# A change to a kernel

A Trainium2 kernel in raw Bass. Each change is traced through the code before it is run; then its result is given, and at the end why.

## The inputs

From the reference program:

~~~python
D_MODEL = 1024
BATCH = 1
SEQ = 512
DEPTH = 2
N_MIXERS = 2
HEAD_DIM = 128
N_MAIN_HEADS = 12
N_MEM_HEADS = 4
N_MEM = 256
INNER = (N_MAIN_HEADS + N_MEM_HEADS) * HEAD_DIM
MAIN_W = N_MAIN_HEADS * HEAD_DIM
MEM_W = N_MEM_HEADS * HEAD_DIM
RET_KEY_DIM = HEAD_DIM // 2
BLOCK_Q = 128
RET_CHUNK = 128
ROPE_BASE = 10000.0
EPS = 1e-6
NEG = -1e30
FOX_IN = 3 * MAIN_W + N_MAIN_HEADS + MEM_W + INNER
RET_IN = 2 * N_MAIN_HEADS * RET_KEY_DIM + MAIN_W + MEM_W + INNER
N_FOX = len(range(0, DEPTH, N_MIXERS))
N_RET = len(range(1, DEPTH, N_MIXERS))
DEPTH_2 = 1
GRID_W = 64
CTX_LEN = 256
D_HYENA = 512
D_GLA = D_MODEL - D_HYENA
GLA_HEADS = 4
GLA_DK = D_GLA // 2
GLA_DV = D_GLA
GLA_HEAD_DK = GLA_DK // GLA_HEADS
GLA_HEAD_DV = GLA_DV // GLA_HEADS
GATE_RANK = 16
GATE_NORMALIZER = 16.0
GLA_CHUNK = 64
SHORT_CONV = 3
FILTER_EMB = 33
FILTER_BANDS = (FILTER_EMB - 1) // 2
FILTER_HIDDEN = 64
FAST_DECAY_PCT = 0.3
SLOW_DECAY_PCT = 1.5
DECAY_TARGET = 1e-2
D_FF = 4 * D_MODEL
def setup_inputs(seed=0):
    out = dict(first_inputs(seed))
    for name, value in second_inputs(seed + 1).items():
        if name != "x":
            out[name + "_2"] = value
    return out
def setup_inputs(seed=0):
    import zlib
    import numpy as np
    out = dict(_drawn_inputs(seed))
    spreads = {}
    factors = {'mem_norm_g': 8.0,
     'ctx_2': 3.322,
     'c_ctx_2': 4.573,
     'conv_b_2': 4.389,
     'gk_w_fwd_2': 3.048,
     'gk_b_fwd_2': 8.0,
     'gk_w_bwd_2': 4.036,
     'gk_b_bwd_2': 8.0,
     'gla_norm_2': 8.0,
     'norm_mlp_2': 3.795}
    for name, (base, spread) in spreads.items():
        noise = np.random.default_rng([zlib.crc32(name.encode()), seed]).standard_normal(out[name].shape)
        drawn = base * np.exp(spread * noise) if base else spread * noise
        out[name] = __import__('jax').numpy.asarray(drawn.astype(out[name].dtype))
    for name, factor in factors.items():
        out[name] = (out[name] * factor).astype(out[name].dtype)
    return out
~~~

## The kernel

This version passes the check below. Parts that the changes do not touch are left out, as marked.

~~~python
import math
from contextlib import ExitStack
import numpy as np
import concourse.bass as bass
from concourse import mybir
ALU = mybir.AluOpType
ACT = mybir.ActivationFunctionType
AX = mybir.AxisListType
F32 = mybir.dt.float32
F32R = mybir.dt.float32r
BF16 = mybir.dt.bfloat16
U32 = mybir.dt.uint32
# ... lines 13 to 117 left out
    def also(self, *name):
        self.marks.at[name] = self, self.n
    def last(self):
        return self, self.n
# ... lines 122 to 124 left out
    def wait_ge(self, *marks):
        for m in marks:
            if m and self.seen.get(m[0], 0) < m[1]:
                self.seen[m[0]] = m[1]
                self.eng.wait_ge(m[0].sem, m[1])
class Tally:
    def wait_ge(self, *a):
        pass
    def then_inc(self, *a):
        pass
# ... lines 135 to 187 left out
def build(nc, a, out, stack):
    done = Marks()
# ... lines 190 to 196 left out
    by_pe, by_dve, by_act, by_pool = (signal(n) for n in ("tensor_done", "vector_done", "scalar_done", "gpsimd_done"))
# ... lines 198 to 217 left out
    vm = [at("vm0", [128, 2, T], 112), at("vm1", [128, 2, T], 160)]
# ... lines 219 to 240 left out
    ACC = at("ACC", [128, T], C0 + 24)
    ACC2 = at("ACC2", [128, T], C0 + 22)
    MX = at("MX", [128, 8, 256], 148)
# ... lines 244 to 250 left out
    Sc, PT = at("Sc", [128, 1280], C0 + 16), at("PT", [128, 1280], C0 + 21)
# ... lines 252 to 261 left out
    PT2 = [PT, at("PTodd", [128, 1280], 156)]
# ... lines 263 to 349 left out
    def temp(*name):
        return (T1, T2)[turns[name] % 2]
    def temp_free(*name):
        return done("temp", turns[name] - 2) if turns[name] > 2 else None
    def tensor(pe):
# ... lines 355 to 370 left out
        def features(tag, xh, xl, kts, first, last, banks, u, hi=nothing, lo=nothing, by_k=False, hooks=None, kh=0, keep=False):
# ... lines 372 to 465 left out
        def scales(tag, acc, n):
            pe.wait_ge(done("squared", tag), done("ones"), *free[6])
# ... lines 468 to 474 left out
        def mem_keys(l, j, b, beside=None):
            for kh in range(2):
                u = feed.take()
                w = halves_of(u, 4)
                for nt in range(2):
                    o, c = bank[b][:, 256 * nt:256 * nt + 256], slice(128 * nt, 128 * nt + 128)
                    for k in range(4):
                        kk = 4 * kh + k
                        s0 = kh == 0 and k == 0
                        pe.wait_ge(done("high", u), done("h", "mem", kk), *(free[b] if s0 else ()))
                        mm(o, w[0][:, k, c], MH[:, kk, :], s0 and nt == 0, False)
                        pe.wait_ge(done("l", "mem", kk))
# ... lines 487 to 495 left out
        def mem_values(l, j, b):
            for kh in range(2):
                tokens(("vm", l, j), MH, ML, 2, kh, (b,), feed.take(), lambda k: done("l", "mem", k))
# ... lines 499 to 516 left out
        def mem_attend(l, h):
            pe.wait_ge(done("kept", ("vm", l, h // 2), 0), *free[5])
            for j in range(2):
                pe.wait_ge(done("m pt", l, h, j))
                e = mm(bank[5], vm[l][:, j, 128 * h:128 * h + 128], PT[:, T * j:T * j + T], j == 0, j == 1)
# ... lines 522 to 533 left out
        scales("mem", ACC2, 256)
# ... lines 535 to 585 left out
        def fox_attend(h):
# ... lines 587 to 594 left out
            mm(bank[5][:, 384:T], Vt[:, 3, c], PT[:, 896:1024], False, False)
# ... lines 596 to 678 left out
        def ret_sum(h):
            pe.wait_ge(done("r squared", h), done("ones"), *free[6])
# ... lines 681 to 736 left out
        pe.wait_ge(done("squared", "x2"), *free[6])
        mm(bank[6], ones[:, :], ACC[:, :], True, True).then_inc(*by_pe("sum", "x2"))
        free[6] = (done("sum kept", "x2"),)
        pe.wait_ge(done("squared", "x2 gf"), *free[7])
        mm(bank[7], ones[:, :], ACC2[:, :], True, True).then_inc(*by_pe("sum", "x2 gf"))
# ... lines 742 to 773 left out
        pe.wait_ge(done("squared", "ctx"), *free[4])
# ... lines 775 to 898 left out
        def gla_sum(i, banks):
            for h in range(2):
                k = 4 + 2 * i + h
                pe.wait_ge(done("g squared", i, h), *free[banks[h]])
# ... lines 903 to 949 left out
        def first_scale():
            pe.wait_ge(done("squared", "x3"), *free[6])
            mm(bank[6], ones[:, :], ACC[:, :], True, False)
            pe.wait_ge(done("last square", "x3"))
            mm(bank[6], ones[:, :], temp("last", "x3")[:, :], False, True).then_inc(*by_pe("sum", "x3"))
            by_pe.also("temp", turns["last", "x3"])
# ... lines 956 to 1013 left out
        for src, mark, last in ((ACC, done("squared", "x5"), False), (temp("last", "x5"), None, True)):
            pe.wait_ge(mark)
            for t in range(4):
                if last:
                    pe.wait_ge(done("last square half", t // 2))
# ... lines 1019 to 1027 left out
    def vector(dve):
        eng = dve.eng
        tt, ts = eng.tensor_tensor, eng.tensor_scalar
# ... lines 1031 to 1035 left out
        def turn(*name):
            count[0] += 1
            turns[name] = count[0]
            return temp(*name)
        def temp_used(*name):
            by_dve.also("temp", turns[name])
# ... lines 1042 to 1085 left out
        def add_square(tag, k, n, first=False, last=False, acc=ACC, free=None):
            q = turn("square", tag, k)
            dve.wait_ge(done("square", tag, k), free if first else now["acc", tag])
            if first:
                i = eng.tensor_copy(acc[:, 0:n], q[:, 0:n])
            else:
                i = tt(acc[:, 0:n], acc[:, 0:n], q[:, 0:n], ALU.add)
            i.then_inc(*by_dve())
            now["acc", tag] = by_dve.last()
            temp_used("square", tag, k)
            if last:
                by_dve.also("squared", tag)
        def scaled_low(tag, k, src, g, xh, xl):
            dve.wait_ge(done("h", tag, k))
            stt(xl[:, k, :], src[:, k, :], g, xh[:, k, :].bitcast(F32), ALU.mult, ALU.subtract).then_inc(*by_dve("l", tag, k))
        def store_q(tag, j, scale, rx):
            dve.wait_ge(done("unit", tag, j), done("scale", rx), now["q read"])
            stt(Qt[:, j, :], bank[j], -QSCALE, scale[:, :], ALU.mult, ALU.mult).then_inc(*by_dve("q", tag, j))
            by_dve.also("kept", tag, j)
        def gate_in(tag, j, dst, scale, rx):
            t = turn("gate", tag, j)
            dve.wait_ge(done("unit", tag, j), done("scale", rx), now["z read"])
            tt(dst, bank[j], scale[:, :], ALU.mult).then_inc(*by_dve("kept", tag, j))
            dve.wait_ge(done("tanh", tag, j))
            stt(dst, t[:, :], 1.0, dst, ALU.add, ALU.mult).then_inc(*by_dve("gated", tag, j))
            temp_used("gate", tag, j)
        def gate_plain(tag, j, b, dst):
            t = turn("gate", tag, j)
            dve.wait_ge(done("tanh", tag, j), *wide)
            stt(dst, t[:, :], 1.0, bank[b], ALU.add, ALU.mult).then_inc(*by_dve("gated", tag, j))
            by_dve.also("kept", tag, j)
            temp_used("gate", tag, j)
        def mem_begin(l, h):
            for i in (1, 3):
                dve.wait_ge(done("m scored", l, h, i))
                dve.wait_ge(now["nmx free"])
                eng.tensor_reduce(nmx[:, i - 1:i + 1], bank[2 + i // 2].rearrange("p (i m) -> p i m", i=2), AX.X,
                                  ALU.min).then_inc(*by_dve("m least", l, h))
            now["q read"] = done("m scored", l, h, 3)
            now["nmx free"] = done("m exp", l, h, 3)
        def mem_end(l, h):
            dve.wait_ge(done("m exp", l, h, 3))
            eng.reciprocal(rs[:, 0:4], sm[:, 0:4]).then_inc(*by_dve("m recip", l, h))
            dve.wait_ge(by_dve.last())
            for i in range(4):
                ts(S4[:, i, :], S4[:, i, :], rs[:, i:i + 1], None, ALU.mult).then_inc(*by_dve())
            by_dve.also("m probs", l, h)
        def mem_scores(l, h):
            mem_begin(l, h)
            mem_end(l, h)
        def mem_turn(l, h):
            dve.wait_ge(done("m turned", l, h, 1), now["pt read"])
            eng.tensor_copy(PT[:, T:2 * T], bank[7]).then_inc(*by_dve("m pt", l, h, 1))
        def finish(l, tile, out, gate, gated, b):
            t = turn("out", l, tile)
            dve.wait_ge(out, gated)
            dve.wait_ge(temp_free("out", l, tile))
            stt(t[:, :], bank[b], 0.5, gate, ALU.mult, ALU.mult).then_inc(*by_dve("z used", l, tile))
            now["z read"] = by_dve.last()
            if low_by_dve(l, tile):
                dve.wait_ge(done("h", "o", l, tile), now["z read"])
                tt(OL[:, tile, :], t[:, :], OH[:, tile, :].bitcast(F32), ALU.subtract).then_inc(*by_dve("l", "o", l, tile))
                temp_used("out", l, tile)
        def mem_attend(l, h):
            now["pt read"] = done("m out", l, h)
            tag = ("zm", 2 * l + h // 2)
            finish(l, 12 + h, done("m out", l, h), Zt[:, h % 2, :], done("gated", tag, h % 2), 5)
        def mem_keep(l, j, b):
            dve.wait_ge(done("unit", ("km", l, j), 0), done("scale", "mem"))
            tt(km[l][:, 2 * j:2 * j + 2, :], bank[b].rearrange("p (n t) -> p n t", n=2),
               RM[:, 0:1, :].to_broadcast([128, 2, 256]), ALU.mult).then_inc(*by_dve("kept", ("km", l, j), 0))
        eng.memset(eps[:, 0:1], 1e-6).then_inc(*by_dve())
        eng.memset(one, 1.0).then_inc(*by_dve("eps"))
        eng.memset(Z0[:, :], 0.0).then_inc(*by_dve("zeros"))
        feed.split_next()
        for k in range(8):
            scaled_low("x0", k, X, P("g0", k), HH, HL)
        dve.wait_ge(done("consts"))
        eng.tensor_copy(onesr[:, :], onesf[:, :]).then_inc(*by_dve("ones"))
        feed.split_next()
        feed.take()
        for k in range(8):
            add_square("x0", k, T, k == 0, k == 7)
# ... lines 1169 to 1176 stand in the diff
        feed.unit()
        dve.wait_ge(done("unit", "forget", 0), done("scale", "x0"))
        tt(CT[:, :], bank[4], R[:, :], ALU.mult).then_inc(*by_dve("kept", "forget", 0))
        dve.wait_ge(done("gate abs"))
        ts(CT[:, :], CT[:, :], P("bf"), 0.0, ALU.add, ALU.min).then_inc(*by_dve("gate min"))
        gate_min = by_dve.last()
        mem_keep(0, 0, 2)
        mem_keep(0, 1, 3)
        for n, d in (("c", small["sc"]), ("cc", small["scc"])):
            dve.wait_ge(done("silu", n))
            ts(d[:, :], d[:, :], 1.0, 0.5, ALU.add, ALU.mult).then_inc(*by_dve())
            dve.wait_ge(by_dve.last())
            tt(d[:, :], d[:, :], P(n, 0, 8), ALU.mult).then_inc(*by_dve())
            silu.append(by_dve.last())
        eng.tensor_copy(mask[:, :], maskf[:, :]).then_inc(*by_dve("masks"))
        feed.unit()
        for j in range(2):
            gate_in(("zm", 0), j, Zt[:, j, :], R, "x0")
        mem_begin(0, 0)
        feed.unit()
        mem_end(0, 0)
        dve.wait_ge(done("gate log"), gate_min)
        tt(CB[:, :], CT[:, :], CB[:, :], ALU.subtract).then_inc(*by_dve())
        dve.wait_ge(by_dve.last())
        eng.tensor_tensor_scan(CT[:, :], ones[:, 0:1].to_broadcast([128, T]), CB[:, :], 0.0, ALU.mult,
                               ALU.add).then_inc(*by_dve("gates summed"))
        feed.unit()
        mem_turn(0, 0)
        mem_scores(0, 1)
        feed.unit()
        mem_keep(1, 0, 6)
        mem_attend(0, 0)
        feed.unit()
        for j in range(2):
            store_q(("qm", 1), j, R, "x0")
        mem_turn(0, 1)
        mem_scores(0, 2)
        feed.unit()
        mem_keep(1, 1, 6)
        mem_attend(0, 1)
        feed.unit()
        feed.unit()
        for j in range(2):
            gate_in(("zm", 1), j, Zt[:, j, :], R, "x0")
        mem_turn(0, 2)
        mem_scores(0, 3)
        feed.unit()
        mem_attend(0, 2)
        dve.wait_ge(done("gates turned"))
        eng.tensor_copy(cq, bank[6].rearrange("p (i c) -> p i c", i=4)[:, :, 0:12]).then_inc(*by_dve("cq"))
        ts(CT[:, :], CT[:, :], -1.0, None, ALU.mult).then_inc(*by_dve("sums"))
        def fox_begin(h):
            for i in (3, 2, 0, 1):
                b, n = BK_Q[i], 128 * (i + 1)
                s = Sc[:, OFF_S[i]:OFF_S[i] + n]
                dve.wait_ge(done("f scored", h, 0 if i == 2 else i), done("cb", h), done("cq"), now["s read"])
                o = OFF_Q[i]
                if i:
                    stt(s[:, 0:n - 128], bank[b][:, o:o + n - 128], cq[:, i, h:h + 1], CB[:, 0:n - 128], ALU.subtract,
                        ALU.subtract).then_inc(*by_dve())
                dve.wait_ge(done("masked", h))
                stt(s[:, n - 128:n], bank[b][:, o + n - 128:o + n], cq[:, i, h:h + 1], CM[:, n - 128:n], ALU.subtract,
                    ALU.subtract).then_inc(*by_dve("f shifted", h, i))
                dve.wait_ge(by_dve.last(), now["nmx free"])
                eng.tensor_reduce(nmx[:, i:i + 1], s, AX.X, ALU.min).then_inc(*by_dve("f least", h, i))
            now["nmx free"] = done("f exp", h, 1)
            now["q read"] = done("f scored", h, 1)
        def fox_end(h):
            dve.wait_ge(done("f exp", h, 1))
            eng.reciprocal(rs[:, 0:4], sm[:, 0:4]).then_inc(*by_dve("f recip", h))
            dve.wait_ge(by_dve.last())
            for i in (3, 2, 0, 1):
                s = Sc[:, OFF_S[i]:OFF_S[i] + 128 * (i + 1)]
                ts(s, s, rs[:, i:i + 1], None, ALU.mult).then_inc(*by_dve())
            by_dve.also("f probs", h)
        def fox_scores(h):
            fox_begin(h)
            fox_end(h)
        def fox_turn(h):
            dve.wait_ge(now["pt read"])
# ... lines 1257 to 1298 left out
        def project_out(l, steps):
# ... lines 1300 to 1307 left out
            def squares(t):
                add_square(tag, t, T, t == 0, t == 7, free=free)
                if l == 1:
                    add_square("x2 gf", t, T, t == 0, t == 7, ACC2)
# ... lines 1312 to 1353 left out
        def rotate(p):
            read = done("r scored", p - 1, 2, 1) if p else done("m scored", 1, 3, 3)
            t = turn("rotate q", p)
            dve.wait_ge(done("kept", ("rqk", p), 0), turned, temp_free("rotate q", p))
# ... lines 1358 to 1365 left out
            dve.wait_ge(temp_free("rotate k", p))
# ... lines 1367 to 1397 left out
        def ret_square(h):
            dve.wait_ge(done("r square", h))
            tt(OL[:, h, :], SQ[:, :], OH[:, h, :].bitcast(F32), ALU.subtract).then_inc(*by_dve("r squared", h))
# ... lines 1401 to 1435 left out
        def filter_taps(t):
# ... lines 1437 to 1447 left out
            for d in range(2):
                add_square("taps", (t, d), T, t + d == 0, False, EN)
# ... lines 1450 to 1485 left out
        def normed(tag, src, gain, scale, n, bias, xh, xl):
            def low(k):
                t = temp("normed", tag, k)
# ... lines 1489 to 1492 left out
            for k in range(8):
                t = turn("normed", tag, k)
                dve.wait_ge(temp_free("normed", tag, k))
# ... lines 1496 to 1502 left out
        dve.wait_ge(done("scale", "x2"), temp_free("second scale"))
# ... lines 1504 to 1548 left out
        for k in range(8):
            add_square("ctx", k, 256, k == 0, k == 7, free=done("sum", "x2"))
# ... lines 1551 to 1673 left out
        def gla_square(i, h):
            k, t = 4 + 2 * i + h, turn("g square", i, h)
            dve.wait_ge(done("g square", i, h))
            tt(YL[:, k, :], t[:, :], YH[:, k, :].bitcast(F32), ALU.subtract).then_inc(*by_dve("g squared", i, h))
            temp_used("g square", i, h)
        def gla_norm(i, h, banks):
# ... lines 1680 to 1684 left out
            dve.wait_ge(by_dve.last(), temp_free("g out", i, h))
            stt(t[:, :], bank[4 + h], 0.5, RH[h][:, :], ALU.mult, ALU.mult).then_inc(*by_dve("g out", i, h))
        def gla_low(i, h):
            k, t = 4 + 2 * i + h, temp("g out", i, h)
# ... lines 1689 to 1744 left out
        def out2_keep(n):
            for j in range(2):
# ... lines 1747 to 1751 left out
                else:
                    add_square("x3", t, T, t == 0, t == 6, free=done("sum", "ctx"))
# ... lines 1754 to 1784 left out
        def square(g, k, t):
# ... lines 1786 to 1828 left out
        def up(u):
# ... lines 1830 to 1839 left out
            for j in range(2):
                k = 2 * (u % 2) + j
                t = turn("hidden", g, k)
                square(g, k, t)
                if made[0] % 3 == 0:
                    temp_used("hidden", g, k)
            if u == 1:
                for j in range(2):
                    square(g, j, E[j])
                x_whole(0)
        def down(g, n):
            for j in range(2):
# ... lines 1852 to 1863 left out
                if g == 7:
                    add_square("x5", t, T, t == 0, t == 6, free=done("sum", "x3"))
# ... lines 1866 to 1879 left out
    def scalar(act):
# ... lines 1881 to 1903 left out
        def square(tag, k, src, n, *marks, scale=1.0):
            q = temp("square", tag, k)
            act.wait_ge(*marks, temp_free("square", tag, k))
            fn(q[:, 0:n], src, ACT.Square, scale=scale).then_inc(*by_act("square", tag, k))
        def last_square(tag, src, mark):
            q = temp("last", tag)
            act.wait_ge(mark, temp_free("last", tag))
            fn(q[:, :], src, ACT.Square).then_inc(*by_act("last square", tag))
# ... lines 1912 to 1928 left out
        def tanh_kept(tag, j, dst):
            t = temp("gate", tag, j)
            act.wait_ge(done("kept", tag, j), temp_free("gate", tag, j))
            fn(t[:, :], dst, ACT.Tanh, scale=0.5).then_inc(*by_act("tanh", tag, j))
        def tanh_bank(tag, j, b):
            t = temp("gate", tag, j)
            act.wait_ge(done("unit", tag, j), temp_free("gate", tag, j))
# ... lines 1936 to 1942 left out
        def mem_turn(l, h):
            act.wait_ge(done("m turned", l, h, 0), now["pt read"])
            copy(PT[:, 0:T], bank[4]).then_inc(*by_act("m pt", l, h, 0))
            now["s read"] = done("m turned", l, h, 1)
        def finish(l, tile):
            t = temp("out", l, tile)
# ... lines 1949 to 1953 left out
        def mem_values(l, j, b):
            feed.unit()
            act.wait_ge(done("unit", ("vm", l, j), 0), done("scale col", "mem"))
            for t in range(2):
                fn(vm[l][:, t, 256 * j:256 * j + 256], bank[b][:, 256 * t:256 * t + 256], ACT.Copy,
                   scale=rcol[:, t:t + 1]).then_inc(*by_act("kept", ("vm", l, j), 0))
# ... lines 1960 to 1964 left out
        for k in range(8):
            square("x0", k, X[:, k, :], T, done("x in", k // 2))
        for k in range(8):
            scaled_high("mem", k, MX, P("gm", k), MH, done("mem in", k // 4))
# ... lines 1969 to 1971 left out
        scales("mem", 256, RM[:, 0, :], 0)
# ... lines 1973 to 2010 left out
        def fox_turn(h):
# ... lines 2012 to 2015 left out
            copy(PT[:, 896:1024], bank[3][:, 384:512]).then_inc(*by_act("f pt", h, 3))
# ... lines 2017 to 2053 left out
        def project_out(l, steps):
            tag = ("x1", "x2")[l]
            def squares(n, j):
                t, m = 2 * n + j, done("kept", ("out", l, n), j)
                square(tag, t, X[:, t, :], T, m, now["pt read"])
                if l == 1:
                    square("x2 gf", t, X[:, t, :], T, m, scale=P("gf", t))
# ... lines 2061 to 2094 left out
        def ret_square(h):
# ... lines 2096 to 2098 left out
            copy(OH[:, h, :], SQ[:, :]).then_inc(*by_act("r square", h))
            now["sq free"] = done("r squared", h)
# ... lines 2101 to 2148 left out
        def filter_taps(t):
            act.wait_ge(done("del"), done("decayed", t - 1, 1) if t else done("layer", 2))
            fn(FZ[:, :], DEL[:, :], ACT.Exp, scale=P("nt", t)).then_inc(*by_act("window", t))
            for d, y in enumerate((FA, A1)):
                square("taps", (t, d), y[:, :], T, done("taps made", t))
# ... lines 2154 to 2184 left out
        def normed_high(tag, n, bias, xh):
            for k in range(8):
                t = temp("normed", tag, k)
# ... lines 2188 to 2192 left out
        fn(R2[:, :], temp("second scale")[:, :], ACT.Ln, scale=1.0 / 1024, bias=eps[:, 0:1]).then_inc(*by_act())
        by_act.also("temp", turns["second scale",])
# ... lines 2195 to 2205 left out
        for half in range(2):
# ... lines 2207 to 2215 left out
            for j in range(2):
                c = 2 * half + j
                conv(("hv", half), j, j, 8 + c, temp("conv", c)[:, :], temp_free("conv", c))
        for k in range(8):
            square("ctx", k, CX[:, k, :], 256, done("cx"))
# ... lines 2221 to 2237 left out
        def hyena_out(c):
            t = temp("hyena", c)
            act.wait_ge(done("inverse", c), done("filter scale"), temp_free("hyena", c))
# ... lines 2241 to 2254 left out
        def both_gates(d):
            tiles = [temp("decay", d, n) for n in range(2)] + [T3]
            for n, b in enumerate((2, 3, 7)):
                act.wait_ge(done("gate", d, n), temp_free("decay", d, n) if n < 2 else done("lg", 0, 2) if d else None)
# ... lines 2259 to 2293 left out
        def gla_square(i, h):
            k, t = 4 + 2 * i + h, temp("g square", i, h)
            act.wait_ge(done("across", 1) if i else done("within", 0, 1, h), temp_free("g square", i, h))
            fn(t[:, :], bank[4 + h], ACT.Square).then_inc(*by_act())
            act.wait_ge(by_act.last())
            copy(YH[:, k, :], t[:, :]).then_inc(*by_act("g square", i, h))
# ... lines 2300 to 2306 left out
        def gla_norm(i, h):
            k, t = 4 + 2 * i + h, temp("g out", i, h)
# ... lines 2309 to 2344 left out
        def out2_keep(n):
            for j in range(2):
# ... lines 2347 to 2349 left out
                else:
                    square("x3", t, X[:, t, :], T, m)
# ... lines 2352 to 2379 left out
        def up(u):
            feed.unit()
            g = u // 2
            if u >= SEVEN:
                act.wait_ge(done("seven", u, 1, 0), done("kept", ("up", u - 1), 0) if u > SEVEN else done("x sums", 1))
                copy(PS[:, 0, :], bank[2][:, 256:512]).then_inc(*by_act("first product", u))
                for j in (1, 0):
                    k = 2 * (u % 2) + j
                    act.wait_ge(done("seven summed", u, j), temp_free("hidden", g, k))
                    fn(temp("hidden", g, k)[:, :].rearrange("p (a c) -> p a c", a=2), of_seven(j), ACT.Relu).then_inc(*by_act("relu", g, k))
                for k in (2 * (u % 2) + 1, 2 * (u % 2)):
                    high(g, k, temp("hidden", g, k))
                return
            if u > 1:
                x_sums_high(u - 2)
            for j in range(2):
                k = 2 * (u % 2) + j
                t = temp("hidden", g, k)
                act.wait_ge(done("unit", ("up", u), j), temp_free("hidden", g, k))
                fn(t[:, :], bank[j + (2 if u == 1 else 4)], ACT.Relu).then_inc(*by_act("relu", g, k))
                by_act.also("kept", ("up", u), j)
                high(g, k, t)
            if u == 1:
                for j in range(2):
                    high(g, j, E[j])
        def down(g, n):
            if (g, n) == (7, 0):
                fn(sm[:, 0:1], one, ACT.Sqrt).then_inc(*by_act())
            feed.take()
            for j in range(2):
                t, m = 2 * n + j, done("kept", ("down", g, n), j)
                if g == 7 and t == 7:
                    q = temp("last", "x5")
                    act.wait_ge(temp_free("last", "x5"))
                    for h in range(2):
                        c = slice(256 * h, 256 * h + 256)
                        act.wait_ge(done("last tile", h))
                        fn(q[:, c], X[:, t, c], ACT.Square).then_inc(*by_act("last square half", h))
                elif g == 7:
                    square("x5", t, X[:, t, :], T, m)
                if g == 7:
                    act.wait_ge(m, done("seven", 15, 1, 3))
                    fn(XG[:, t, :], X[:, t, :], ACT.Copy, scale=P("gfin", t)).then_inc(*by_act("weighted", t))
        for step in FF[1:]:
            (up if step[0] == "up" else down)(*step[1:])
        act.wait_ge(done("sum col", "x5"))
        fn(col[:, 0:4], bank[6][:, 0:4], ACT.Sqrt, scale=1.0 / 1024, bias=eps[:, 0:1]).then_inc(*by_act("root"))
        by_act.also("sums read")
        act.wait_ge(done("root inverse"))
        for half in range(2):
            for t in (0, 2):
                act.wait_ge(done("turned out", t, half))
                fn(XT[:, t, 512 * half:512 * half + 512], bank[END_BANKS[half][t]], ACT.Copy,
                   scale=col[:, 4 + t:5 + t]).then_inc(*by_act("final", t, half))
    def gpsimd(pool):
        tt = pool.eng.tensor_tensor
        def split(i, u):
            if u not in DVE_LOW and u not in S_AT:
                q = u % NW
                pool.wait_ge(done("high", u))
                if PLAN[i][0] == "g":
                    w = gate_columns(u)
                    tt(w[:, :, 32:64], gate_rows(i), w[:, :, 0:32].bitcast(F32), ALU.subtract).then_inc(*by_pool("low", u))
                    by_pool.also("raw free", i)
                    return
                tt(wl[:, q, :], raw[:, i % NRAW, :], wh[:, q, :].bitcast(F32), ALU.subtract).then_inc(*by_pool("low", u))
                by_pool.also("raw free", i)
            if PLAN[i][0] == "s":
                v = S_AT[u]
                pool.wait_ge(done("sums high", u))
                tt(SL_[:, v % NS, :], WS[:, v % 2, :], SH_[:, v % NS, :].bitcast(F32), ALU.subtract).then_inc(*by_pool("sums low", u))
        feed = Feed(split)
        def finish(l, tile):
            if not low_by_dve(l, tile):
                t = temp("out", l, tile)
                pool.wait_ge(done("h", "o", l, tile), done("z used", l, tile))
                tt(OL[:, tile, :], t[:, :], OH[:, tile, :].bitcast(F32), ALU.subtract).then_inc(*by_pool("l", "o", l, tile))
                by_pool.also("temp", turns["out", l, tile])
        def units(n):
            for _ in range(n):
                feed.unit()
        feed.split_next()
        feed.split_next()
# ... lines 2463 to 2471 stand in the diff
        finish(0, 13)
        units(3)
        finish(0, 14)
        def mask_sums(h):
            pool.wait_ge(done("cb", h), done("masks"), done("f shifted", h - 1, 1) if h else done("sums kept"))
            tt(CM[:, :].rearrange("p (i m) -> p i m", i=4), CB[:, :].rearrange("p (i m) -> p i m", i=4),
               mask[:, :].rearrange("p (i m) -> p i m", i=1).to_broadcast([128, 4, 128]), ALU.add).then_inc(*by_pool("masked", h))
        mask_sums(0)
        for p in range(6):
            units(1)
            for j in range(2):
                pool.wait_ge(done("k high", p, j), done("kept", ("fk", p), j))
                tt(KL[:, j, :], Kt[:, j, :], KH[:, j, :].bitcast(F32), ALU.subtract).then_inc(*by_pool("k low", p, j))
            units(1)
            for j in range(2):
                pool.wait_ge(done("q high", p, j), done("kept", ("fq", p), j))
                tt(QL[:, j, :], Qt[:, j, :], QH[:, j, :].bitcast(F32), ALU.subtract).then_inc(*by_pool("q low", p, j))
            finish(0, 2 * p - 1 if p else 15)
            mask_sums(2 * p + 1)
            units(2)
            finish(0, 2 * p)
            if p < 5:
                mask_sums(2 * p + 2)
        for i in range(16):
            feed.take()
            if i == 1:
                finish(0, 11)
        units(2)
        feed.unit(lambda: finish(1, 12))
        feed.unit(lambda: finish(1, 13))
        finish(1, 14)
        def weighted_low(h):
            pool.wait_ge(done("r ph", h), done("r pt", h, 2))
            tt(RPL[h % 2][:, :], PT2[h % 2][:, 0:1152], RPH[h % 2][:, :].bitcast(F32), ALU.subtract).then_inc(*by_pool("r pl", h))
        for p in range(6):
            feed.unit((lambda: finish(1, 2 * p - 2)) if p else None)
            if not p:
                finish(1, 15)
            feed.unit()
            if p:
                finish(1, 2 * p - 1)
            feed.unit(lambda: weighted_low(2 * p))
            weighted_low(2 * p + 1)
        for i in range(16):
            feed.take()
            if i < 2:
                finish(1, 10 + i)
        feed.split_next()
        units(5)
        tm = [0]
        def product(ft):
            for n, op in ((2, ALU.add), (3, ALU.add), (0, ALU.subtract), (1, ALU.subtract)):
                y, a, b = Y[:, 4 * ft + n, :], TM[(tm[0] + 1) % 4][:, :], TM[(tm[0] + 2) % 4][:, :]
                tm[0] += 3
                if n % 2:
                    pool.wait_ge(done("times", ft, n, 1))
                    tt(y, y, a, ALU.add).then_inc(*by_pool("y half", ft, n))
                pool.wait_ge(done("times summed", ft, n), done("y half", ft, n))
                tt(y, y, b, op).then_inc(*by_pool("y made", ft, n))
                if ft or n < 2:
                    by_pool.also("y", ft, n)
        product(0)
        units(1)
        feed.split_next()
        product(1)
        units(2)
        for c in (1, 2):
            t = temp("hyena", c)
            pool.wait_ge(done("h", "y", c), done("hyena", c))
            tt(YL[:, c, :], t[:, :], YH[:, c, :].bitcast(F32), ALU.subtract).then_inc(*by_pool("l", "y", c))
            by_pool.also("temp", turns["hyena", c])
        feed.take()
        units(2)
        def gla_scale(i):
            for d in range(2):
                x = EM[EM_TURN["decays", i, d]]
                pool.wait_ge(done("em", i, d), done("kept", ("gk", 0), i))
                tt(KI[i][d][:, :], kT[:, i, :], x[:, :], ALU.mult).then_inc(*by_pool("ki", i, d))
        def zero_scores(i, mark):
            pool.wait_ge(mark)
            for d in range(2):
                for h in range(2):
                    pool.eng.memset(AT[i][d][h][:, :], 0.0).then_inc(*by_pool("zeroed", i))
# ... lines 2555 to 2565 left out
        def low(g, k, t):
            made[0] += 1
            if made[0] % 3 or g >= SEVEN // 2:
                pool.wait_ge(done("h", "f", g, k), done("f", g, k))
                tt(FLO[g % 2][:, k, :], t[:, :], FHI[g % 2][:, k, :].bitcast(F32), ALU.subtract).then_inc(*by_pool("l", "f", g, k))
                return True
        def up(u):
            feed.unit()
            g = u // 2
            for k in (1, 0) if u >= SEVEN else (0, 1):
                k += 2 * (u % 2)
                if low(g, k, temp("hidden", g, k)):
                    by_pool.also("temp", turns["hidden", g, k])
# ... lines 2579 to 2586 left out
    def sync(sp):
# ... lines 2588 to 2605 left out
        for i in range(2):
            dma(MX[:, 4 * i:4 * i + 4, :], a["memT"][:, 4 * i:4 * i + 4, :]).then_inc(*mem_in[i]("mem in", i))
# ... lines 2608 to 2719 left out
    done.complete = True
# ... lines 2721 to 2773 left out
def layout(x):
# ... lines 2775 to 2828 left out
    arrays = dict(fw=fw, fo=fo, gkw=gkw, ctxT=turned(n["ctx_2"]), wst=wst, par=par, xT=turned(n["x"]), memT=turned(n["mem"]), **constants())
# ... lines 2830 to 2842 left out
~~~

## The check

Each version is built for the chip and then run in the instruction-level simulator with its race detector on. The run must end, and the outputs must be finite and agree with the reference within bounds. A version can fail by a data race, a semaphore race, a deadlock, NaN or inf, wrong values, a read of memory that it has not written, or a refusal by the build. The simulator fills memory that was never written with NaN and refuses most reads of bytes that still belong to an earlier tile.

## Change 1, to the kernel above

~~~diff
--- before.py
+++ after.py
@@ -1169,8 +1169,6 @@
         for k in range(8):
             scaled_low("mem", k, MX, P("gm", k), MH, ML)
         feed.unit()
-        for k in range(8):
-            add_square("mem", k, 256, k == 0, k == 7, ACC2)
         feed.unit()
         for j in range(2):
             store_q(("qm", 0), j, R, "x0")
@@ -2463,9 +2461,13 @@
         feed.take()
         units(1)
         for k in range(8):
-            q = temp("square", "mem", k)
-            pool.wait_ge(done("mem in", k // 4), temp_free("square", "mem", k))
-            tt(q[:, 0:256], MX[:, k, :], MX[:, k, :], ALU.mult).then_inc(*by_pool("square", "mem", k))
+            q = PT[:, 256 * (k % 2):256 * (k % 2) + 256] if k else ACC2[:, 0:256]
+            pool.wait_ge(done("mem in", k // 4), done("l", "mem", 7), by_pool.last() if k else None)
+            tt(q, MX[:, k, :], MX[:, k, :], ALU.mult).then_inc(*by_pool())
+            if k:
+                pool.wait_ge(by_pool.last())
+                tt(ACC2[:, 0:256], ACC2[:, 0:256], q, ALU.add).then_inc(*by_pool())
+        by_pool.also("squared", "mem")
         units(6)
         finish(0, 12)
         units(2)
~~~

### Trace

1. Hunks.
   - Hunk 1 (vector): removes the eight `add_square("mem", k, 256, k == 0, k == 7, ACC2)`, and with them eight `turn("square","mem",k)`, their `temp_used`, and the `squared` mark from Vector.
   - Hunk 2 (gpsimd): the square goes to `PT[:, 256*(k%2):256*(k%2)+256]`, or straight to `ACC2[:, 0:256]` at k=0. It waits on `mem in`, `l mem 7` and its own last increment. A Pool add into `ACC2[:, 0:256]` follows, and `by_pool.also("squared","mem")` comes last.

2. Are marks left without a producer?
   - The printed reader of `squared mem` is `scales("mem", ACC2, 256)` through `pe.wait_ge(done("squared", tag), ...)`. Pool now makes that mark at the eighth add.
   - The mark `square mem k` was read inside `add_square`, which is gone for this tag.
   - The turns of the T1/T2 rotation go away on both sides: `turn`, `temp_used` and Pool's `temp`/`temp_free` on this name are all removed, and later names draw their parity from the same `turns`. This closes on the printed lines.

3. Can the new wait on `l mem 7` deadlock?
   - Vector gives it in `scaled_low("mem", k, ...)`, before its next `feed.unit()`, after `done("h", tag, k)`.
   - Scalar makes `h mem` after the x0 squares, from `done("mem in", k // 4)`. The x0 squares need Vector's `add_square("x0", ...)`, which precedes the mem lows.
   - Pool's feed steps before the loop are unchanged, and `units(6)` comes after it. Nothing printed on the path to `l mem 7` needs Pool's later units. The Feed body is left out, so a cycle through it is not shown but not excluded.

4. Are the new operands legal and ordered on GpSimd?
   - MX, PT and ACC2 are SBUF tensors, used here in slices of 256 columns each; no PSUM operand appears.
   - The Trainium skill's GPSIMD page says consecutive Pool instructions are no barrier between cores. Here every square waits on `by_pool.last()`, and every add is preceded by `pool.wait_ge(by_pool.last())`. The chain square, add, square is therefore serial, and the last increment covers all eight tiles.

5. Where do PT and ACC2 lie?
   - The declarations are `ACC2 = at("ACC2", [128, T], C0 + 22)`, `ACC = at("ACC", [128, T], C0 + 24)`, `Sc` at `C0 + 16` and `PT` at `C0 + 21`, both [128, 1280].
   - Unit of the offset: Sc takes 1280 × 4 = 5120 bytes, exactly the step from 16 to 21. ACC2 takes 512 × 4 = 2048 bytes, exactly the step from 22 to 24. The unit is KiB per partition with 4-byte elements.
   - PT covers C0+21 to C0+26, so it overlays ACC2 (22 to 24) and ACC (24 to 26).
   - `PT[:, 0:256]` is C0+21 to C0+22, clear of ACC2.
   - `PT[:, 256:512]` is C0+22 to C0+23, and `ACC2[:, 0:256]` is C0+22 to C0+23. They are the same bytes.

6. Does that alias spoil the sum? Let s_k be the square of tile k.
   - k=0: ACC2 = s0.
   - k=1: q is `PT[:, 256:512]`. The multiply overwrites ACC2 with s1, then the add gives s1 + s1 = 2·s1. s0 is lost.
   - k=2: q is `PT[:, 0:256]`; ACC2 = 2·s1 + s2.
   - k=3: overwritten again, ACC2 = 2·s3.
   - k=7: ACC2 = 2·s7.
   - `squared mem` therefore publishes 2·s7 in place of s0 + … + s7. All accesses are Pool's own and ordered by step 4, so this is no race.

7. Where does the value go?
   - The ones-matmul in `scales("mem", ACC2, 256)` sums it over partitions, giving about a quarter of the true sum for like-sized tiles. The reciprocal root then comes out near twice its value, varying per token.
   - It feeds `RM`, used in `mem_keep` for km, and `rcol`, used in `mem_values` for vm. The memory logits and values are off by about two, in both layers. `mem_norm_g` is scaled by 8, which keeps this branch large. The sum of squares stays positive, so results are finite.

8. Do the new PT writes collide with other users?
   - ACC for x0 starts at C0+24, past column 512, so it is untouched.
   - The first printed writers of PT, `copy(PT[:, 0:T], bank[4])` and Vector's `mem_turn`, follow `m turned`, which depends on scores of kept mem keys, hence on the mem scale and on `squared mem`.
   - Earlier owners of C0+21 to C0+23, if any, are in left-out lines.

9. Weighing: the alias at odd k is certain on every schedule and gives finite wrong memory scales. A hidden overlay race or feed cycle is only possible, on lines not printed. The forecast is wrong values from the memory branch.

Verdict before the run: it gives wrong values (chance of passing: 3 in 100).

### Result

The version read memory that it had not written, or went out of bounds.

~~~text
RuntimeError: Attempt to read data for sbuf tensor ACC2_88 (id: 45) accessed memory that's potentially conflicting with
  - PT_101 (line 196, 
~~~

## Trying a fix

Steps 5 and 6 found the alias: at k=1 the multiply into `PT[:, 256:512]` claims `ACC2[:, 0:256]`, so the add's read names ACC2_88 against PT_101. The repair needs scratch outside ACC2; after `l mem 7`, MX's own slice likely has no other reader.

~~~diff
--- before.py
+++ after.py
@@ -2462,5 +2462,5 @@
         units(1)
         for k in range(8):
-            q = PT[:, 256 * (k % 2):256 * (k % 2) + 256] if k else ACC2[:, 0:256]
+            q = MX[:, k, :] if k else ACC2[:, 0:256]
             pool.wait_ge(done("mem in", k // 4), done("l", "mem", 7), by_pool.last() if k else None)
             tt(q, MX[:, k, :], MX[:, k, :], ALU.mult).then_inc(*by_pool())
~~~

Squaring tile k in place keeps ACC2 intact between adds, so the eight squares sum correctly, and the two existing waits keep the chain serial. Vector's low of tile 7 follows every printed Scalar and Vector read of MX. MX covers 148 to 156, clear of ACC2. The remaining risks are a left-out reader of MX, a left-out later owner of those bytes that does not wait for Pool, and a feed cycle through the wait on `l mem 7`. Chance of passing: 77 in 100.

The patched version passed the check.

The pass confirms that `MX[:, k, :]` as scratch removes the overwrite of `ACC2`; the patched version was not run on a chip. It cures the fault, adds no wait and keeps the sum on Pool. It gives up the tiles in MX, which are squared in place from k = 1; that nothing left out still needs them was a guess. `PT[:, 0:256]` for every k from 1 on would also clear `ACC2`.

## Why change 1 failed

The deciding rule is the stated check: the simulator refuses most reads of bytes that still belong to an earlier tile, whatever order the waits give. Before the change each square went to a T1/T2 temporary, and the sum alone used `ACC2`.

A chip would be harmed too: the code's arithmetic destroys s0 and leaves 2·s7 after the eighth tile (not run).

The trace in hindsight. Steps 5 and 6 found the alias and k = 1 as the first overwrite. Step 6 went wrong by carrying the arithmetic on past k = 1: "the add gives s1 + s1 = 2·s1". It assumed that the add would be executed. That add reads through `ACC2` bytes last written through `PT`. Asking which name last wrote them would have shown that the run ends there, before any output is compared.

Step 9 then ranked wrong values first, although the refusal comes at the second tile and the comparison only after the run. The sum 2·s7 stands as what the bytes would hold without the check, and step 7's estimate follows from it for tiles of like size; it was not run.

Step 2 miscounts: k = 0 has no add, so the mark `squared mem` comes at the seventh add, not the "eighth add"; nothing rests on it. Step 4's serial chain holds (the square at k = 0 has no `by_pool.last()` wait, and needs none for the chain), but it orders the accesses and says nothing about which name owns the bytes.

The pass of the patched version, which keeps the wait on `l mem 7`, also answers the feed cycle that step 3 left open: there is none.

To carry over. When a change borrows part of an overlaid buffer as scratch, work out its byte range against every operand of the same loop; where two names share bytes, look for a read under one name after a write under the other, which this simulator in most cases refuses before wrong values can be compared.
